# A change to a kernel

A Trainium2 kernel in raw Bass. Each change is traced through the code before it is run; then its result is given, and at the end why.

## The inputs

From the reference program:

~~~python
D_MODEL = 1024
BATCH = 1
SEQ = 512
DEPTH = 2
N_MIXERS = 2
N_DIFF_LAYERS = (DEPTH + 1) // 2
N_SWA_LAYERS = DEPTH // 2
DIFF_HEADS = 8
DIFF_HEAD_DIM = D_MODEL // DIFF_HEADS // 2
DIFF_Q_BLOCK = 128
SWA_Q_HEADS = 16
SWA_KV_HEADS = 4
SWA_GROUP = SWA_Q_HEADS // SWA_KV_HEADS
SWA_HEAD_DIM = D_MODEL // SWA_Q_HEADS
WINDOW = 128
SWA_BLOCK = WINDOW
ROPE_DIM = 64
ROPE_THETA = 10000.0
D_FF = 2816
CONV_WIDTH = 3
PLE_DIM = 256
EPS = 1e-6
DEPTH_2 = 1
CONV_CH = D_MODEL // 2
CONV_WIDTH_2 = 31
N_HEADS = 8
HEAD_DIM = 64
ATTN_WIDTH = N_HEADS * HEAD_DIM
D_FF_2 = ((8 * D_MODEL // 3 + 255) // 256) * 256
Q_BLOCK = 128
COL_SIZES = (2 * CONV_CH,
             ATTN_WIDTH,
             ATTN_WIDTH,
             ATTN_WIDTH,
             N_HEADS,
             D_MODEL,
             D_MODEL)
IN_COLS = sum(COL_SIZES)
COL_SPLITS = tuple(int(s) for s in np.cumsum(COL_SIZES)[:-1])
_drawn_inputs = setup_inputs
def setup_inputs(seed=0):
    out = dict(first_inputs(seed))
    for name, value in second_inputs(seed + 1).items():
        if name != "x":
            out[name + "_2"] = value
    return out
def setup_inputs(seed=0):
    import zlib
    import numpy as np
    out = dict(_drawn_inputs(seed))
    spreads = {}
    factors = {'ple_norm': 5.292,
     'swa_sinks': 8.0,
     'ffn_conv_b': 3.106,
     'g_mix_2': 5.589,
     'b_dw_2': 4.161,
     'g_conv_ln_2': 22.287,
     'b_conv_ln_2': 23.206,
     'g_q_2': 8.0,
     'g_k_2': 8.0,
     'g_ffn_2': 10.949}
    for name, (base, spread) in spreads.items():
        noise = np.random.default_rng([zlib.crc32(name.encode()), seed]).standard_normal(out[name].shape)
        drawn = base * np.exp(spread * noise) if base else spread * noise
        out[name] = __import__('jax').numpy.asarray(drawn.astype(out[name].dtype))
    for name, factor in factors.items():
        out[name] = (out[name] * factor).astype(out[name].dtype)
    return out
~~~

## The kernel

This version passes the check below. Parts that the changes do not touch are left out, as marked.

~~~python
from contextlib import ExitStack
import numpy as np
import concourse.bass as bass
from concourse import mybir
ALU = mybir.AluOpType
ACT = mybir.ActivationFunctionType
F32 = mybir.dt.float32
F32R = mybir.dt.float32r
I32 = mybir.dt.int32
AX = mybir.AxisListType.X
P = 128
T = 512
TB = T // P
# ... lines 14 to 19 left out
RAWS = 2
# ... lines 21 to 45 left out
SLAB0, BEFORE = {}, {}
_s, _count = 0, [0] * BANKS
for _name, _ns, _nt in STAGES:
    SLAB0[_name] = _s
# ... lines 50 to 54 left out
SLABS = _s
assert SLABS % RING == 0
JOIN = [("gate", m) for m in range(8)] + [("conv", q) for q in range(4)]
JOIN_SLAB, JOIN_TILE = {}, {}
# ... lines 59 to 97 left out
class Own:
    def __init__(self, eng, sem):
        self.eng, self.sem, self.n = eng, sem, 0
    def step(self, ins):
        ins.then_inc(self.sem, 1)
        self.n = self.n + 1
# ... lines 104 to 121 left out
    bank = banks[j % len(banks)]
    earlier = sum(banks[t % len(banks)] == bank for t in range(j))
    return bank, BEFORE[stage][bank] + earlier + i
def build(nc, xT, pT, posd, wts, par, con, lamd, outT):
    ctx = ExitStack()
    with ctx:
        def sb(name, shape, dt=F32):
            return ctx.enter_context(nc.sbuf_tensor(name, shape, dt))
        def sem(name):
            return ctx.enter_context(nc.semaphore(name))
        raw = sb("raw", [P, RAWS, D])
        whi = sb("whi", [P, RING, D], F32R)
        wlo = sb("wlo", [P, RING, D], F32R)
# ... lines 135 to 142 stand in the diff
        acc = sb("acc", [P, T])
        sq = sb("sq", [P, 2, T])
        cosT = sb("cosT", [P, T])
# ... lines 146 to 149 left out
        constR = sb("constR", [P, 3, P], F32R)
# ... lines 151 to 171 left out
        PS = ctx.enter_context(nc.psum_tensor("PS", [P, 8, T], F32))
# ... lines 173 to 187 left out
        def f32(a):
            return a.bitcast(F32)
# ... lines 190 to 200 left out
        OA = ar(5120, 8)
# ... lines 202 to 204 left out
        atmp, prob3, qraw3, OA3 = ar(0, 6), ar(0, 4), ar(2048, 2), ar(3072, 4)
        G, t3, gates = ar(0, 8), ar(4096, 2), ar(4096, 6)
        def join_gate_of(m):
            return gates[:, m, :] if m < 6 else sq[:, m - 6, :]
        apad = AR[:, 5120:5120 + CT * PADW].rearrange("p (c t) -> p c t", c=CT)
# ... lines 210 to 215 stand in the diff
        slab_done = sem("slab_done")
        tile_free = [sem(f"tile_free{n}") for n in range(BANKS)]
        par_in, con_in, pos_in, lam_in, p_in = (
# ... lines 219 to 226 left out
        vhi_ready, pad_ready = sem("vhi_ready"), sem("pad_ready")
        sin_ready, exchanged = sem("sin_ready"), [sem(f"exchanged{n}") for n in range(2)]
        swap_ready, rope_ready, qhi_ready, q_ready = (
            sem("swap_ready"), sem("rope_ready"), sem("qhi_ready"), sem("q_ready"))
        score_done, max_ready, exp_ready, prob_ready = (
            sem("score_done"), sem("max_ready"), sem("exp_ready"), sem("prob_ready"))
        trans_done, pthi_ready, pt_ready, pv_done, o_ready = (
            sem("trans_done"), sem("pthi_ready"), sem("pt_ready"), sem("pv_done"), sem("o_ready"))
# ... lines 235 to 237 left out
        obc_done, onorm_ready, ohi_ready, o_split = (
            sem("obc_done"), sem("onorm_ready"), sem("ohi_ready"), sem("o_split"))
# ... lines 240 to 252 left out
        chi_ready, c_split = sem("chi_ready"), sem("c_split")
        f_done, f_lin, f_exp, cum_ready, cchi_ready, cc_ready = (
            sem("f_done"), sem("f_lin"), sem("f_exp"), sem("cum_ready"), sem("cchi_ready"),
# ... lines 256 to 261 stand in the diff
        block = ctx.enter_context(nc.Block())
        NORMS = ["attn0", "ffn0", "ple0", "attn1", "ffn1", "ple1", "final", "mix", "ffn2"]
        SPLITS = [n for n in NORMS if n != "mix"]
        GAIN = {"attn0": ("attn_norm", 0), "attn1": ("attn_norm", 8), "ffn0": ("ffn_norm", 0),
                "ffn1": ("ffn_norm", 8), "ple0": ("ple_norm", 0), "ple1": ("ple_norm", 8),
                "final": ("both", 0), "ffn2": ("g_ffn", 0)}
        BUF = {"attn0": 0, "ffn0": 1, "ple0": 1, "attn1": 0, "ffn1": 1, "ple1": 1, "final": 0, "ffn2": 0}
        TAPS_A_TILE = 5
# ... lines 270 to 281 stand in the diff
            if kind == 2:
                lo, hi = max(qb - 1, 0), min(qb + 1, TB - 1)
                masks = [(qb - 1 - lo, 1)] * (qb > 0) + [(qb + 1 - lo, 2)] * (qb < TB - 1)
                return lo, hi - lo + 1, masks
            return 0, qb + 1, [(qb, 2)]
        SC0 = {1: 0, 2: 64, 3: 128}
# ... lines 288 to 294 stand in the diff
            p, r = (g + first) // 4, (g + first) % 4
            t, part, parts = {1: (2 * p - 2 + r // 2, r % 2, 2), 2: (p, r, 4),
                              3: (2 * p + r // 2, r % 2, 2)}[kind]
            return (t, part, parts) if t < NPROJ[kind] and part >= 0 else None
        PROJ = {1: "qk1", 2: "kq2", 3: "qk3"}
        AHEAD = {1: 1, 2: 2, 3: 1}
        HP = {1: 1, 2: 2, 3: 2}
        VALUES = {("v1", 0): (2, 3, 0, 1), ("v1", 1): range(TB), ("v2", 0): range(TB), ("v3", 0): range(TB)}
# ... lines 303 to 313 left out
        NPROJ = {1: 14, 2: 8, 3: 8}
# ... lines 315 to 340 left out
        def keys_of(buf, kind, g):
            v, half = buf.rearrange("p a t -> p (a t)"), g // GROUP % 2
            lo, n = {1: (1024 * half, 4), 2: (1536 * half, 6), 3: (2048 * (1 - half), 4 + 4 * half)}[kind]
            return v[:, lo:lo + n * 2 * P].rearrange("p (r c) -> p r c", c=2 * P)
        def row_of(kind, g, s, k):
            if kind == 1:
                return k
            qb = g % 4
            base = band(kind, qb - qb % 2)[0]
            return (3 if kind == 2 else 2 + 2 * (g // GROUP % 2)) * s + k - base
        def transposed(buf, kind, g, s):
            first, nb, _ = band(kind, g % 4)
# ... lines 353 to 357 left out
        def _(sp):
            def load(s, slot, freed):
                if freed is not None:
                    sp.wait_ge(lo_ready, freed)
                sp.dma_start(raw[:, slot, :], wts[s]).then_inc(raw_ready[slot], 16)
            for s in range(4):
                load(s, s % RAWS, s - 1 if s >= RAWS else None)
            def exchange(n):
                sp.wait_ge(sin_ready, n - 1)
                sp.wait_ge(rope_ready, n - 1)
                for to, of in ((0, 32), (32, 0), (64, 96), (96, 64)):
                    sp.dma_start(swap[to:to + 32, n % 2, :], qraw[of:of + 32, n % 2, :])\
                        .then_inc(exchanged[n % 2], 16)
            first = SLAB0["qk1"] + 6
            for s in range(4, (first + NPROJ[1] + 3) // 4 * 4):
# ... lines 373 to 379 stand in the diff
                bank, before = tile_of("down2.2", m // 4, m % 4)
                sp.wait_ge(tile_free[bank], before + 2)
                sp.dma_start(outT[:, m, :], X[:, m, :]).then_inc(out_stored, 16)
            sp.wait_ge(out_stored, 16 * KC)
        @block.gpsimd
        def _(pool):
            with pool.Fori(0, SLABS // 4) as i:
                for j in range(4):
                    pool.wait_ge(hi_ready, 4 * i + j + 1)
                    for c in (slice(0, D // 2), slice(D // 2, D)):
                        ins = pool.tensor_tensor(wlo[:, j, c], raw[:, j % RAWS, c],
                                                 f32(whi[:, j, c]), ALU.subtract)
                    ins.then_inc(lo_ready, 1)
        @block.tensor
        def _(pe):
            def mm(out, w, x, start, stop):
                return pe.matmul(out, w, x, start=start, stop=stop)
# ... lines 397 to 406 left out
            def tile(stage, i, j, hi, lo, nk, ready=None, halfway=None, first=0, end=None):
                s, slot, _ = slab_of(stage, i, j)
                bank, _ = tile_of(stage, i, j)
# ... lines 410 to 422 left out
            def norm_sum(norm):
                pe.wait_ge(sq_used, KC * (NORMS.index(norm) + 1))
                src, c = (R, TB) if norm == "mix" else (acc, 0)
# ... lines 426 to 428 left out
            def spread_norm(norm):
                pe.wait_ge(rcol_ready, NORMS.index(norm) + 1)
                src = {"mix": mixc[:, 0:TB], "final": mixc[:, TB:2 * TB]}.get(norm, rcol)
# ... lines 432 to 437 left out
            def tiles(stage, n, hi, lo, nk, ready, norm=None, lead=2, late=1,
# ... lines 439 to 442 left out
                for ks in (range(nk - late), range(nk - late, nk)):
                    for j in range(lead):
                        s, slot, _ = slab_of(stage, 0, j)
# ... lines 446 to 475 left out
            def values(stage, norm, slabs, width, parts, half=0, halfway=None):
                hi, lo, _ = split_of(norm)
                kk = KC // slabs
                for q in parts:
                    s, slot, _ = slab_of(stage, 0, half * slabs + q)
# ... lines 481 to 493 left out
            def project_qk(stage, norm, t, part=0, parts=1):
                hi, lo, _ = split_of(norm)
                s, slot, _ = slab_of(stage, 0, t)
# ... lines 497 to 505 left out
            def first_pair(stage, norm, meanwhile=None):
                hi, lo, ready = split_of(norm)
                for k in range(KC):
# ... lines 509 to 511 left out
                    for t in range(2):
                        s, slot, _ = slab_of(stage, 0, t)
# ... lines 514 to 516 left out
                        c = slice(k * P, k * P + P)
# ... lines 518 to 525 left out
                    pe.wait_ge(tile_free[bank], before + 2)
            def scores(kind, g):
                j, qb = g // 4, g % 4
# ... lines 529 to 541 stand in the diff
                for s in range(2):
                    n = SC0[kind] + 2 * g + s
                    back = {1: 2, 2: 4, 3: 3}[kind]
                    if n >= back:
                        pe.wait_ge(exp_ready, n - back + 1)
                    if kind == 2 and g == 1 and s == 1:
                        bank, before = tile_of("kq2", 0, 0)
                        pe.wait_ge(tile_free[bank], before + 2)
# ... lines 550 to 561 stand in the diff
                    if kind == 3:
                        h = 2 * j + s
                        mm(out, minusR[rows, h:h + 1].broadcast_to((64, P)), cc[rows, keys], False, False)
                for u in range(2):
                    for s, out in enumerate(outs):
                        rows = slice(64 * s, 64 * s + 64)
                        con = constR if u == 0 else constS
                        at = [block for block, _ in masks]
                        blocks = out.rearrange("p (b c) -> p b c", c=P)[:, at[0]:at[-1] + 1:2, :]
                        c = masks[0][1]
                        last = mm(blocks, con[rows, 0, :], con[rows, c:c + len(masks), :], False, u == 1)
                        if u == 1:
                            last.then_inc(score_done, 1)
# ... lines 575 to 586 left out
                                            source[:, k * P:k * P + P], ident)
                    last.then_inc(trans_done, 1)
            def outputs(kind, g):
# ... lines 590 to 596 stand in the diff
                vlo = Blo[1][:, 0:TB * nh * P].rearrange("p (k n c) -> p k n c", k=TB, n=nh)
                q0 = last_qb - 1
                spans = []
                for k in range(TB):
                    qs = [q for q in (q0, last_qb)
                          if band(kind, q)[0] <= k < band(kind, q)[0] + band(kind, q)[1]]
# ... lines 603 to 608 stand in the diff
                for n, (k, a, b, s) in enumerate(work):
                    head = {1: j, 2: 2 * (j // 4) + s, 3: 2 * j + s}[kind]
                    r, c = row_of(kind, g, s, k), (a - q0) * P
                    xs = [keys_of(buf, kind, g)[:, r, c:c + (b - a) * P] for buf in (pthi, ptlo)]
                    last = mm3(PS[:, 7, a * P:b * P], vhi[:, k, head, :], vlo[:, k, head, :],
                               xs[0], xs[1], n == 0, n == len(work) - 1)
                last.then_inc(pv_done, 1)
            def output_sums(h):
# ... lines 617 to 619 left out
                for q in range(4):
                    c = 4 * h + q
                    last = mm(PS[:, 6, c:c + 1], sq[:, h % 2, q * P:q * P + P], one, True, True)
# ... lines 623 to 634 left out
            def half_tile(stage, m, ks):
                s, slot, _ = slab_of(stage, 0, m // 2)
                first = 4 if stage == "o1b" else 0
# ... lines 638 to 640 left out
                for k in ks:
                    if m == 0:
                        pe.wait_ge(o_split, first + k + 1)
# ... lines 644 to 648 left out
            def attention(kind, norm, begin):
                steps = 4 * PAIRS[kind]
# ... lines 651 to 692 left out
            def gate_part(m, part):
                hi, lo, _ = split_of("final")
                s, slot, _ = slab_of("gb3", 0, m)
# ... lines 696 to 704 left out
            def head_sums(t):
                bank, _ = tile_of(*qk3(t))
# ... lines 707 to 711 left out
            def head_spread(t):
                bank, _ = tile_of(*qk3(t))
# ... lines 714 to 825 left out
            for q in range(4):
                s, slot, _ = slab_of("ao3", 0, q)
                two_tiles("ao3", s, slot, 2 * q, lambda k: pthi[:, k, :], lambda k: ptlo[:, k, :])
            for what, n in JOIN:
                s, slot, _ = slab_of("gc3", 0, JOIN_SLAB[what, n])
                first = JOIN_TILE[what, n]
# ... lines 832 to 851 left out
        def _(act):
            own = Own(act, act_step)
            def high(s, slot, half):
                act.wait_ge(raw_ready[slot % RAWS], 16 * half + 16)
                act.activation(whi[:, slot, :], raw[:, slot % RAWS, :], ACT.Copy)\
                   .then_inc(hi_ready, 1)
            def used(stage, i, j, more=True):
                s, slot, half = slab_of(stage, i, j)
# ... lines 860 to 862 left out
            def replaced(stage, j):
                s, slot, half = slab_of(stage, 0, j)
# ... lines 865 to 902 left out
            def values(stage, halves, slabs, width):
                for hf in halves:
                    for q in range(slabs):
                        if (stage, hf) == ("v1", 0) and q == slabs - 1:
                            used(stage, 0, q, False)
                        elif hf or (stage == "v3" and q >= 2):
# ... lines 909 to 916 stand in the diff
                            outs = [(Bhi[1][:, :].rearrange("p (k n) -> p k n", k=TB)
                                     [:, t, hf * T:hf * T + T], PS[:, bank, :])]
                        else:
                            outs = padded(stage, Bhi, PS[:, bank, 0:width], t)
                        for out, src in outs:
                            col = (mixc if stage == "v3" else rcol)[:, t:t + 1]
                            last = act.activation(out, src, ACT.Copy, scale=col)
                        last.then_inc(vhi_ready, 1)
            def swap_halves(stage, t, n):
                used(stage, 0, t, False)
                bank, _ = tile_of(stage, 0, t)
                if n >= 2:
                    act.wait_ge(rope_ready, n - 1)
                for to, of in ((0, 32), (32, 0), (64, 96), (96, 64)):
# ... lines 931 to 954 left out
            def prob_high(kind, g):
                blocks = band(kind, g % 4)[1]
                for s in range(HP[kind]):
                    n = PB0[kind] + HP[kind] * g + s
                    act.wait_ge(trans_done, n + 1)
                    if g // GROUP >= 2:
                        act.wait_ge(pv_done, PV0[kind] + g // GROUP - 1)
                    act.activation(transposed(pthi, kind, g, s), PS[:, 2 + n % 2, 0:blocks * P]
                                   .rearrange("p (k q) -> p k q", k=blocks), ACT.Copy)\
                       .then_inc(pthi_ready, 1)
            def evacuate(kind, j):
# ... lines 966 to 971 stand in the diff
                    act.wait_ge(osum_done, h - 1)
                act.activation(sq[:, h % 2, :], OA[:, h, :], ACT.Square).then_inc(osq_ready, 1)
# ... lines 974 to 976 left out
            def normed_high(h):
                act.wait_ge(onorm_ready, h + 1)
                act.activation(normed_halves(h)[0], OA[:, h, :], ACT.Copy, scale=gs[:, 0:1])\
                   .then_inc(ohi_ready, 1)
            def attention(kind):
                steps = 4 * PAIRS[kind]
# ... lines 983 to 987 left out
                for g in range(steps):
                    begun, halfway = finished(kind, g - 1), finished(kind, g - 2)
                    if g + 1 < steps:
                        exps(kind, g + 1)
                    if kind == 3 and begun is not None:
                        head_square(begun)
                    prob_high(kind, g)
                    if kind == 3 and halfway is not None:
                        head_high(halfway)
                    if kind < 3 and begun is not None:
                        q_high(*place_of(kind, begun))
# ... lines 999 to 1005 stand in the diff
                    if kind == 1:
                        if g in OROOTS:
# ... lines 1008 to 1010 left out
                    if kind == 3 and begun is not None:
                        head_root(begun)
                    done = finished(kind, g)
                    if done is not None and kind == 1:
# ... lines 1015 to 1018 left out
                    if done is not None and kind == 2:
                        swap_halves(PROJ[kind], done, place_of(kind, done)[0])
                    if kind == 2 and halfway is not None:
                        replaced("kq2", halfway)
                    if done is not None and kind == 3:
# ... lines 1024 to 1033 stand in the diff
                n0 = l * FC
                for p, n in enumerate(PARTS):
                    stage = f"up{l}.{p}"
                    def body(i):
                        for pair in range(2):
# ... lines 1039 to 1047 left out
                            if l < 2:
                                act.wait_ge(conv_done, 2 * (n0 + q) + 1)
                                src = cv
                            else:
                                freed(stage, i, 2 * pair)
                                src = us
                            act.activation(us[:, 2 * pair, :] if l < 2 else cv[:, 2 * pair, :],
                                           src[:, 2 * pair, :], ACT.Silu).then_inc(silu_ready, 1)
                            act.wait_ge(act_ready, n0 + q + 1)
                            act.activation(chunks(Bhi[ABUF[l]])[:, 2 * i + pair, :], av[:, pair, :],
                                           ACT.Copy).then_inc(ahi_ready, 1)
# ... lines 1059 to 1063 left out
            def embedding(l, nxt):
                for q in range(2):
                    for m in range(4):
# ... lines 1067 to 1070 left out
                        bank, _ = tile_of(f"pp{l}", 0, 4 * q + m)
# ... lines 1072 to 1086 left out
            def split_p(l):
                act.wait_ge(p_in, 16 * l + 16)
                for k in range(2):
                    act.activation(qkhi[:, 0, k, :], PT[:, k, :], ACT.Copy).then_inc(phi_ready, 1)
# ... lines 1091 to 1170 left out
            act.activation(wfhi[:, :], cpar("w_f", 0, KC * 8), ACT.Copy).then_inc(phi_ready, 1)
# ... lines 1172 to 1193 left out
            def head_square(t):
                act.wait_ge(rope_ready, QT0[3] + t + 1)
# ... lines 1196 to 1221 left out
            ins.then_inc(cchi_ready, 1)
# ... lines 1223 to 1283 left out
        def _(dve):
# ... lines 1285 to 1288 left out
            def scaled(out, stage, i, j):
                bank, _ = tile_of(stage, i, j)
                tt(out, PS[:, bank, :], R[:, :], ALU.mult).then_inc(tile_free[bank], 1)
            def low(norm, m):
                if norm in GAIN:
# ... lines 1294 to 1297 left out
                    stt(chunks(Blo[b])[:, m, :], X[:, m, :], gain(name, col, m),
                        f32(chunks(Bhi[b])[:, m, :]), ALU.mult, ALU.subtract).then_inc(x_split, 1)
            def add_square(norm, m, slot):
                c = KC * NORMS.index(norm) + m
                dve.wait_ge(sq_ready, c + 1)
                tt(acc[:, :], acc[:, :], sq[:, slot, :], ALU.add).then_inc(sq_used, 1)
# ... lines 1304 to 1326 left out
            def residual(stage, norm):
                if norm:
                    clear_sum()
                def body(i):
                    for j in range(4):
# ... lines 1332 to 1334 left out
                        tt(X[:, m, :], X[:, m, :], PS[:, bank, :], ALU.add)\
# ... lines 1336 to 1339 left out
            def values_low(stage, halves, width):
                n0 = {"v1": 0, "v2": 2 * TB, "v3": 3 * TB}[stage]
                for hf in halves:
                    for n, t in enumerate(VALUES[stage, hf]):
                        bank, _ = tile_of(stage, 0, hf * TB + t)
                        dve.wait_ge(vhi_ready, n0 + hf * TB + n + 1)
                        if stage == "v1":
                            v = [b[:, :].rearrange("p (k n) -> p k n", k=TB)[:, t, hf * T:hf * T + T]
# ... lines 1348 to 1354 stand in the diff
                            col = (mixc if stage == "v3" else rcol)[:, t:t + 1]
                            ins = stt(out, src, col, f32(hi), ALU.mult, ALU.subtract)
                            if q == 0 and len(parts) == 2:
                                own.step(ins)
                        ins.then_inc(tile_free[bank], 1)
            def zero_padding(stage):
                nh = 4 if stage == "v2" else 8
                for b in (Bhi[1], Blo[1]):
                    v = b[:, 0:TB * nh * P].rearrange("p (k two c) -> p k two c", two=2, c=P)
                    for u in range(2):
                        dve.memset(f32(v[:, :, u, 64 - 64 * u:P - 64 * u]), 0.0).then_inc(pad_ready, 1)
            def rope(stage, t, n):
                bank, before = tile_of(stage, 0, t)
                b = n % 2
                dve.wait_ge(swap_ready, n + 1 if n < 2 else n - QT0[2] + 3)
                if n >= 2:
                    dve.wait_ge(q_ready, n - 1)
# ... lines 1372 to 1376 left out
                tt(qraw[:, b, :], qraw[:, b, :], swap[:, b, :], ALU.add).then_inc(rope_ready, 1)
            def rope_sin(t):
                n = t + 2
                done("qk1", 0, t)
                bank, _ = tile_of("qk1", 0, t)
                dve.wait_ge(q_ready, n - 1)
# ... lines 1383 to 1391 left out
            def q_low(n, b, which):
                dve.wait_ge(qhi_ready, n + 1)
                stt(qklo[:, b, which, :], qraw[:, n % 2, :], (QSCALE, 1.0)[which],
                    f32(qkhi[:, b, which, :]), ALU.mult, ALU.subtract).then_inc(q_ready, 1)
            def maxima(kind, g):
                nb = band(kind, g % 4)[1]
                for s in range(2):
                    n = SC0[kind] + 2 * g + s
                    dve.wait_ge(score_done, n + 1)
                    src, c = PS[:, score_bank(kind, n), 0:nb * P], n % 4
# ... lines 1402 to 1407 left out
                if kind == 2:
# ... lines 1409 to 1414 left out
                    dve.wait_ge(max_ready, SC0[2] + 2 * g + 2)
                    tt(sdiff[:, c:c + 2], nmax[:, c:c + 2], minus_sinks, ALU.subtract)\
                        .then_inc(sdiff_ready, 1)
            def normalise(kind, g):
# ... lines 1419 to 1426 left out
                if kind == 1:
# ... lines 1428 to 1432 left out
                    stt(pr[:, b + 1, :], pr[:, b + 1, :], rinv[:, c:c + 1], pr[:, b, :],
                        ALU.mult, ALU.add).then_inc(prob_ready, 1)
# ... lines 1435 to 1440 left out
            def prob_low(kind, g):
                blocks = band(kind, g % 4)[1]
# ... lines 1443 to 1448 left out
            def norm_output(h):
                dve.wait_ge(obc_done, h + 1)
                tt(OA[:, h, :], OA[:, h, :], PS[:, spread_bank(h), :], ALU.mult).then_inc(onorm_ready, 1)
            def normed_low(h):
                dve.wait_ge(ohi_ready, h + 1)
                hi, lo = normed_halves(h)
                stt(lo, OA[:, h, :], gs[:, 0:1], f32(hi), ALU.mult, ALU.subtract).then_inc(o_split, 1)
# ... lines 1456 to 1458 left out
            def output_variance(b):
                c = slice(4 * BATCHES[b][0], 4 * BATCHES[b][1])
# ... lines 1461 to 1463 left out
                stt(epsq[:, c], PS[:, 6, c], 1.0 / P, epsq[:, c], ALU.mult, ALU.add)\
                    .then_inc(ovar_ready, 1)
            def add_half(stage, m):
                if m % 2:
                    done(stage, 0, m // 2)
                else:
# ... lines 1470 to 1475 stand in the diff
                dve.wait_ge(ohi_ready, OP0[3 if src is OA3 else 2] + c + 1)
                tt(lo, src[:, c, :], f32(hi), ALU.subtract).then_inc(o_split, 1)
            def attention(kind):
                steps = 4 * PAIRS[kind]
                if kind == 2:
                    maxima(kind, 1)
# ... lines 1482 to 1485 left out
                for g in range(steps):
                    begun, halfway = finished(kind, g - 1), finished(kind, g - 2)
                    if kind == 3 and g and halfway is not None:
                        head_inverse(halfway)
                    if g + AHEAD[kind] < steps:
                        maxima(kind, g + AHEAD[kind])
                    if kind == 3 and begun is not None:
# ... lines 1493 to 1511 left out
                    if kind == 3 and halfway is not None:
                        head_low(halfway)
                    if kind == 1 and finished(1, g) is not None:
                        rope_sin(finished(1, g))
                    if kind == 1:
# ... lines 1517 to 1520 left out
                        if g in SPREAD:
                            norm_output(SPREAD[g])
# ... lines 1523 to 1530 stand in the diff
                for p, n in enumerate(PARTS):
                    stage = f"up{l}.{p}"
                    def body(i):
                        for pair in range(2):
# ... lines 1535 to 1538 left out
                            if l < 2:
                                for u in range(2):
# ... lines 1541 to 1545 left out
                                    stt(c[:, 0:T - 1], x[:, 1:T], conv_w[:, l, 2, u, bass.ds(q, 1)],
                                        c[:, 0:T - 1], ALU.mult, ALU.add).then_inc(conv_done, 1)
# ... lines 1548 to 1571 left out
            def embedding(l, nxt):
                factor(f"ple{l}")
                clear_sum()
                for m in range(KC + 2):
# ... lines 1576 to 1578 left out
                    if 1 <= m <= KC:
# ... lines 1580 to 1583 left out
                        tt(X[:, c, :], X[:, c, :], PS[:, 7, :], ALU.add).then_inc(ple_added, 1)
# ... lines 1585 to 1597 left out
            for m in range(KC):
                dve.wait_ge(sq_ready, m + 1)
                tt(acc[:, :], acc[:, :], first_square(m), ALU.add).then_inc(sq_used, 1)
# ... lines 1601 to 1644 left out
            dve.tensor_reduce(lam[:, 0:2], M, AX, ALU.add).then_inc(consts_ready, 1)
# ... lines 1646 to 1679 left out
            for m in range(KC + 1):
                if m < KC:
                    add_half("o1b", m)
                if m:
# ... lines 1684 to 1690 stand in the diff
                rope("kq2a", t, QT0[2] + t)
            for t in range(2):
                q_low(QT0[2] + t, 0, 1 - t)
            values_low("v2", (0,), 256)
            maxima(2, 0)
            normalise(2, 0)
            rope("kq2", 0, QT0[2] + 2)
            attention(2)
            output_low(OA, 7)
# ... lines 1700 to 1707 left out
            for m in range(KC):
                c = KC * NORMS.index("mix") + m
                dve.wait_ge(sq_ready, c + 1)
                tt(R[:, :], R[:, :], sq[:, m % 2, :], ALU.add).then_inc(sq_used, 1)
# ... lines 1712 to 1725 left out
            def final_norm():
                dve.wait_ge(rspread, NORMS.index("mix") + 1)
                for m in range(KC):
                    ins = stt(X[:, m, :], X[:, m, :], cpar("final_norm", m), PS[:, 7, :], ALU.mult, ALU.mult)
                ins.then_inc(r_ready, 1)
            queue = [(c + u, w) for c in (0, 2) for w in range(TAPS) for u in range(2)]
            def taps(n):
                for _ in range(min(n, len(queue))):
                    c, w = queue.pop(0)
                    src = apad[:, c, w:w + T]
# ... lines 1736 to 1738 left out
                    if w == 0:
                        ins = ts(out, src, k, cpar("b_dw", c), ALU.mult, ALU.add)
                    else:
                        dve.wait_ge(dve_tap[c], w)
                        ins = stt(out, src, k, sums, ALU.mult, ALU.add)
                    if w == TAPS - 1:
                        ins.then_inc(taps_done, 1)
                    else:
                        ins.then_inc(dve_tap[c], 1)
# ... lines 1748 to 1764 left out
            def head_scaled(t):
                done(*qk3(t))
                bank, _ = tile_of(*qk3(t))
                if t >= 2:
                    dve.wait_ge(q_ready, QT0[3] + t - 1)
# ... lines 1770 to 1793 left out
            def head_norm(t):
                bank, _ = tile_of(*qk3(t))
                dve.wait_ge(hspread, t + 1)
                dve.wait_ge(rope_ready, QT0[3] + t + 1)
                tt(qraw3[:, t % 2, :], qraw3[:, t % 2, :], PS[:, bank, :], ALU.mult)\
                    .then_inc(tile_free[bank], 1)
            def head_low(t):
                _, b, u = place_of(3, t)
                dve.wait_ge(qhi_ready, QT0[3] + t + 1)
                stt(qklo[:, b, u, :], qraw3[:, u, :], gs[:, 1 + u:2 + u], f32(qkhi[:, b, u, :]),
                    ALU.mult, ALU.subtract).then_inc(q_ready, 1)
# ... lines 1805 to 1813 left out
            ins.then_inc(cc_ready, 1)
# ... lines 1815 to 1842 left out
            def join_conv(q):
                done("gc3", 0, JOIN_SLAB["conv", q])
                for u in range(2):
# ... lines 1846 to 1851 left out
                    tt(G[:, m, :], G[:, m, :], t, ALU.add).then_inc(a_ready, 1)
# ... lines 1853 to 1888 left out
    at = [0]
# ... lines 1890 to 1892 left out
    def tiles(w, cols, nk=KC, rows=None):
# ... lines 1894 to 1929 left out
    for half in range(2):
# ... lines 1931 to 1969 left out
        lo, hi = PCOLS[name]
# ... lines 1971 to 2015 left out
~~~

## The check

Each version is built for the chip and then run in the instruction-level simulator with its race detector on. The run must end, and the outputs must be finite and agree with the reference within bounds. A version can fail by a data race, a semaphore race, a deadlock, NaN or inf, wrong values, a read of memory that it has not written, or a refusal by the build. The simulator fills memory that was never written with NaN and refuses most reads of bytes that still belong to an earlier tile.

## Change 1, to the kernel above

~~~diff
--- before.py
+++ after.py
@@ -135,8 +135,8 @@
         X = sb("X", [P, KC, T])
         Bhi = [sb(f"Bhi{n}", [P, KC * T], F32R) for n in range(2)]
         Blo = [sb(f"Blo{n}", [P, KC * T], F32R) for n in range(2)]
-        qkhi = sb("qkhi", [P, 2, 2, T], F32R)
-        qklo = sb("qklo", [P, 2, 2, T], F32R)
+        qk = sb("qk", [P, 2, 2, 2, T], F32R)
+        qkhi, qklo = qk[:, 0], qk[:, 1]
         pthi = sb("pthi", [P, 6, T], F32R)
         ptlo = sb("ptlo", [P, 6, T], F32R)
         R = sb("R", [P, T])
@@ -210,6 +210,8 @@
         cvo = ar(7296, 4)
         frow = AR[0:8, 3072:3072 + 3 * T].rearrange("p (n t) -> p n t", n=3)
         angs = ar(5120, 6)
+        stackq = Bhi[1][:, TB * T:].rearrange("p (b s t) -> p b s t", b=2, s=2)
+        stackk = Blo[1][:, :].rearrange("p (h l t) -> p h l t", h=4, l=2)
         raw_ready = [sem(f"raw_ready{n}") for n in range(RAWS)]
         hi_ready = sem("hi_ready")
         lo_ready = sem("lo_ready")
@@ -256,6 +258,9 @@
             sem("cc_ready"))
         hsum_done, hsq_ready, hroot_ready = sem("hsum_done"), sem("hsq_ready"), sem("hroot_ready")
         hinv_ready, hspread = sem("hinv_ready"), sem("hspread")
+        qstacked = [sem(f"qstacked{n}") for n in range(2)]
+        kstacked = [sem(f"kstacked{n}") for n in range(2)]
+        part_ready = sem("part_ready")
         dve_tap = [sem(f"dve_tap{c}") for c in range(CT)]
         dve_step, act_step = sem("dve_step"), sem("act_step")
         out_stored = sem("out_stored")
@@ -270,12 +275,13 @@
         TAPS_A_STEP = (3, 3, 2, 1)
         ABUF = {0: 0, 1: 0, 2: 1}
         PAIRS = {1: 8, 2: 8, 3: 4}
-        def padded(stage, B, src, t):
+        def padded(stage, B, src, t, low=False):
             nh = 4 if stage == "v2" else 8
             v = B[1][:, 0:TB * nh * P].rearrange("p (k n c) -> p k n c", k=TB, n=nh)[:, t]
             v = v.rearrange("p (n two) c -> p n two c", two=2)
             s = src.rearrange("p (n two c) -> p n two c", two=2, c=64)
-            return [(v[:, :, u, 64 * u:64 * u + 64], s[:, :, u, :]) for u in range(2)]
+            at = [64 * u if not low else 64 - 64 * u for u in range(2)]
+            return [(v[:, :, u, at[u]:at[u] + 64], s[:, :, u, :]) for u in range(2)]
         def band(kind, qb):
             if kind == 1:
                 return 0, TB, []
@@ -288,7 +294,7 @@
         PB0 = {1: 0, 2: 32, 3: 96}
         GROUP = 2
         PV0 = {1: 0, 2: 16, 3: 32}
-        OP0 = {1: 0, 2: 8, 3: 16}
+        OP0 = {1: 0, 2: 8, 3: 24}
         QT0 = {1: 0, 2: 16, 3: 26}
         def piece(kind, g):
             first = 7 if kind == 1 else 8
@@ -373,7 +379,40 @@
                 if first <= s < first + NPROJ[1]:
                     exchange(s - first + 2)
                 load(s, s % RAWS, s - 1)
-            with sp.Fori((first + NPROJ[1] + 3) // 4, SLABS // 4) as i:
+            def stack_keys(kb):
+                n = QT0[2] + 2 * kb
+                sp.wait_ge(q_ready, n + 1)
+                for s in range(2):
+                    rows = slice(64 * s, 64 * s + 64)
+                    for to in range(0, P, 64):
+                        sp.dma_start(f32(stackk[to:to + 64, 2 * kb + s, :, :]), f32(qk[rows, :, kb, 1, :]))\
+                            .then_inc(kstacked[kb], 16)
+            def stack_queries(j):
+                b = j % 2
+                sp.wait_ge(q_ready, QT0[2] + (1 if j == 0 else j + 2) + 1)
+                if j >= 2:
+                    sp.wait_ge(score_done, SC0[2] + 8 * (j - 1))
+                for s in range(2):
+                    rows = slice(64 * s, 64 * s + 64)
+                    for half in range(2):
+                        to = 64 * (half ^ s)
+                        sp.dma_start(f32(stackq[to:to + 64, b, s, :]), f32(qk[rows, half, b, 0, :]))\
+                            .then_inc(qstacked[b], 16)
+            begin, of_k, of_q = SLAB0["kq2a"] // 4 * 4, SLAB0["kq2a"], SLAB0["kq2"]
+            end = -(-(of_q + NPROJ[2] + 6) // 4) * 4
+            stacks = {of_k + 6: (stack_keys, 0), of_k + 7: (stack_queries, 0),
+                      of_q + 6: (stack_keys, 1)}
+            for j in range(1, 8):
+                stacks[of_q + j + 6] = (stack_queries, j)
+            with sp.Fori((first + NPROJ[1] + 3) // 4, begin // 4) as i:
+                for j in range(4):
+                    load(4 * i + j, j % RAWS, 4 * i + j - 1)
+            for s in range(begin, end):
+                load(s, s % RAWS, s - 1)
+                if s in stacks:
+                    stack, n = stacks[s]
+                    stack(n)
+            with sp.Fori(end // 4, SLABS // 4) as i:
                 for j in range(4):
                     load(4 * i + j, j % RAWS, 4 * i + j - 1)
             for m in range(KC):
@@ -529,13 +568,16 @@
                 b = j % 2
                 kb = j // 4 if kind == 2 else b
                 first, nb, masks = band(kind, qb)
-                if g == 0 and kind > 1:
+                if g == 0 and kind == 3:
                     pe.wait_ge(swapped_ready, 2)
                 if g == {2: 1, 3: 0}.get(kind):
                     all_values(kind)
-                if qb == 0:
-                    pe.wait_ge(q_ready, QT0[kind] + {1: 2 * j + 2, 2: 2 if j == 0 else j + 3,
-                                                     3: 2 * j + 2}[kind])
+                if qb == 0 and kind == 2:
+                    pe.wait_ge(qstacked[b], 64 * (j // 2 + 1))
+                    if j % 4 == 0:
+                        pe.wait_ge(kstacked[kb], 64)
+                elif qb == 0:
+                    pe.wait_ge(q_ready, QT0[kind] + 2 * j + 2)
                     if kind == 3 and j == 0:
                         pe.wait_ge(cc_ready, 1)
                 outs = []
@@ -550,12 +592,21 @@
                     rows, cols = slice(64 * s, 64 * s + 64), slice(qb * P, qb * P + P)
                     keys = slice(first * P, (first + nb) * P)
                     out = PS[:, score_bank(kind, n), 0:nb * P]
+                    if kind == 2:
+                        for half in range(2):
+                            mm(out, stackq[:, b, s, cols], stackk[:, 2 * kb + s, half, keys],
+                               half == 0, False)
+                        blocks = out.rearrange("p (b c) -> p b c", c=P)
+                        at, c = [block for block, _ in masks], masks[0][1]
+                        mm(blocks[:, at[0]:at[-1] + 1:2, :], constR[:, 0, :], constR[:, c:c + len(masks), :],
+                           False, True).then_inc(score_done, 1)
+                        continue
                     last = mm3(out, qkhi[rows, b, 0, cols], qklo[rows, b, 0, cols],
                                qkhi[rows, kb, 1, keys], qklo[rows, kb, 1, keys], True, kind == 1)
                     if kind == 1:
                         last.then_inc(score_done, 1)
                     outs.append(out)
-                if kind == 1:
+                if kind < 3:
                     return
                 for s, out in enumerate(outs):
                     rows = slice(64 * s, 64 * s + 64)
@@ -590,7 +641,9 @@
                 j, last_qb = g // 4, g % 4
                 heads = HP[kind]
                 pe.wait_ge(pt_ready, PB0[kind] + heads * (g + 1))
-                if last_qb == GROUP - 1 and OP0[kind] + j:
+                if kind == 2:
+                    pe.wait_ge(o_ready, OP0[2] + g // GROUP)
+                elif last_qb == GROUP - 1 and OP0[kind] + j:
                     pe.wait_ge(o_ready, OP0[kind] + j)
                 nh = {1: 8, 2: 4, 3: 8}[kind]
                 vhi = Bhi[1][:, 0:TB * nh * P].rearrange("p (k n c) -> p k n c", k=TB, n=nh)
@@ -603,6 +656,17 @@
                     if qs:
                         spans.append((len(qs) == 2, k, qs[0], qs[-1] + 1))
                 spans.sort(reverse=True)
+                if kind == 2:
+                    for s in range(2):
+                        head = 2 * (j // 4) + s
+                        for n, (_, k, a, b) in enumerate(spans):
+                            r, c = row_of(kind, g, s, k), (a - q0) * P
+                            out = PS[:, 7, 2 * P * s + c:2 * P * s + (b - q0) * P]
+                            for half, buf in enumerate((pthi, ptlo)):
+                                last = mm(out, vhi[:, k, head, :], keys_of(buf, kind, g)[:, r, c:c + (b - a) * P],
+                                          n == 0 and half == 0, n == len(spans) - 1 and half == 1)
+                    last.then_inc(pv_done, 1)
+                    return
                 work = [(k, a, b, 0) for _, k, a, b in spans]
                 if kind != 1:
                     work += [(k, a, b, 1) for _, k, a, b in reversed(spans)]
@@ -909,8 +973,8 @@
                             used(stage, 0, hf * slabs + q)
                     if hf == 0:
                         act.wait_ge(rcol_ready, 1 + NORMS.index({"v1": "attn0", "v2": "attn1", "v3": "mix"}[stage]))
-                        if stage != "v1":
-                            act.wait_ge(pad_ready, {"v2": 4, "v3": 8}[stage])
+                        if stage == "v3":
+                            act.wait_ge(pad_ready, 4)
                     for t in VALUES[stage, hf]:
                         bank, _ = tile_of(stage, 0, hf * TB + t)
                         if stage == "v1":
@@ -966,6 +1030,11 @@
                 act.wait_ge(pv_done, PV0[kind] + (j + 1) * (4 // GROUP))
                 act.activation((OA3 if kind == 3 else OA)[:, j, :], PS[:, 7, :], ACT.Copy)\
                    .then_inc(o_ready, 1)
+            def evacuate_part(e):
+                act.wait_ge(pv_done, PV0[2] + e + 1)
+                j, c = e // 2, slice(2 * P * (e % 2), 2 * P * (e % 2) + 2 * P)
+                act.activation(OA[0:64, j, c], PS[64:128, 7, 0:2 * P], ACT.Copy)
+                act.activation(OA[64:128, j, c], PS[0:64, 7, 2 * P:4 * P], ACT.Copy).then_inc(part_ready, 1)
             def output_square(h):
                 act.wait_ge(o_ready, h + 1)
                 if h >= 2:
@@ -999,7 +1068,9 @@
                     if kind == 2:
                         for c in OSPLIT.get(g, ()):
                             output_high(OA, c)
-                    if g % 4 == 0 and g:
+                    if kind == 2 and g % GROUP == 0 and g:
+                        evacuate_part(g // GROUP - 1)
+                    if kind != 2 and g % 4 == 0 and g:
                         evacuate(kind, g // 4 - 1)
                         if kind == 1:
                             output_square(g // 4 - 1)
@@ -1024,10 +1095,13 @@
                         used(*qk3(done))
                     if kind == 3 and g == steps - 1:
                         used("gb3", 0, 0)
-                evacuate(kind, PAIRS[kind] - 1)
+                if kind == 2:
+                    evacuate_part(steps // GROUP - 1)
+                else:
+                    evacuate(kind, PAIRS[kind] - 1)
             def output_high(src, c):
                 hi = pthi[:, c, :] if src is OA3 else chunks(Bhi[0])[:, c, :]
-                act.wait_ge(o_ready, (OP0[3] if src is OA3 else OP0[2]) + c + 1)
+                act.wait_ge(o_ready, OP0[3] + c + 1 if src is OA3 else OP0[2] + 2 * c + 2)
                 act.activation(hi, src[:, c, :], ACT.Copy).then_inc(ohi_ready, 1)
             def feed_forward(l, last=False):
                 root(f"ffn{l}")
@@ -1348,7 +1422,7 @@
                                  for b in (Blo[1], Bhi[1])]
                             parts = [(v[0], PS[:, bank, :], v[1])]
                         else:
-                            lo = padded(stage, Blo, PS[:, bank, 0:width], t)
+                            lo = padded(stage, Bhi if stage == "v2" else Blo, PS[:, bank, 0:width], t, stage == "v2")
                             hi = padded(stage, Bhi, PS[:, bank, 0:width], t)
                             parts = [(a, s, b) for (a, s), (b, _) in zip(lo, hi)]
                         for q, (out, src, hi) in enumerate(parts):
@@ -1470,6 +1544,15 @@
                     dve.wait_ge(half_done, m // 2 + (5 if stage == "o1b" else 1))
                 bank, _ = tile_of(stage, 0, m)
                 tt(X[:, m, :], X[:, m, :], PS[:, bank, :], ALU.add).then_inc(tile_free[bank], 1)
+            def add_parts(e):
+                j, c = e // 2, slice(2 * P * (e % 2), 2 * P * (e % 2) + 2 * P)
+                dve.wait_ge(part_ready, e + 1)
+                for s in range(2):
+                    rows = slice(64 * s, 64 * s + 64)
+                    ins = tt(OA[rows, j, c], OA[rows, j, c], PS[rows, 7, 2 * P * s:2 * P * s + 2 * P], ALU.add)
+                    if s == 0:
+                        own.step(ins)
+                ins.then_inc(o_ready, 1)
             def output_low(src, c):
                 hi, lo = ((pthi[:, c, :], ptlo[:, c, :]) if src is OA3 else
                           (chunks(Bhi[0])[:, c, :], chunks(Blo[0])[:, c, :]))
@@ -1523,8 +1606,12 @@
                         if g in OTILE:
                             add_half("o1a", OTILE[g])
                     if kind == 2:
+                        if g and g % GROUP == 0:
+                            add_parts(g // GROUP - 1)
                         for c in OSPLIT.get(g, ()):
                             output_low(OA, c)
+                if kind == 2:
+                    add_parts(steps // GROUP - 1)
             def feed_forward(l):
                 factor(f"ffn{l}")
                 n0 = l * FC
@@ -1684,7 +1771,6 @@
                     low_and_add("ffn0", m - 1, (m - 1) % 2)
             feed_forward(0)
             embedding(0, "attn1")
-            zero_padding("v2")
             factor("attn1")
             rope_tables()
             for t in range(2):
~~~

### Trace

1. The diff, in order.
- `qk` [P,2,2,2,T] replaces `qkhi` and `qklo`, which become views of it.
- `stackq` is Bhi[1] columns 2048 to 4095; `stackk` is all of Blo[1].
- New semaphores: `qstacked[2]`, `kstacked[2]`, `part_ready`.
- `padded` gains `low`. `OP0[3]` goes from 16 to 24.
- SP gains `stack_keys` and `stack_queries`, and its load loop is split in three.
- `scores` for kind 2: two K=128 matmuls plus one mask matmul. The `swapped_ready` wait stays for kind 3 only.
- `outputs` for kind 2: separate 256-column halves of bank 7, one per head.
- ACT: `pad_ready` counts change; `evacuate_part` is new; `output_high` waits for other counts.
- DVE: values low go into Bhi[1]; `add_parts` is new; `zero_padding("v2")` goes.

2. Shapes. `stackq`: 4096-2048 = 2048 = 2*2*512. `stackk`: 4096 = 4*2*512. `qk` has the bytes of the two old tensors, so space does not grow. v2 values take `0:TB*nh*P` = 4*4*128 = 2048 columns, so `stackq` starts just after them. Kind 2 no longer reads `vlo` from Blo[1].

3. Score algebra. For s=0, `to = 64*(half^s)` puts qhi on 0:64 and qlo on 64:128; for s=1 they are swapped. `stackk` holds [khi, klo] for that head on both partition halves. Matmul half 0 gives (qhi+qlo)·khi and half 1 gives (qhi+qlo)·klo. Nothing depends on the swap direction. The sum is the full product.

4. Masks. qb=0: masks [(1,2)]. qb=1: [(0,1),(2,2)], slice 0:3:2, c=1. qb=3: [(0,1)]. The slices match the old ones. The old form used 64 rows of constR and 64 of constS, fitting a swapped copy, so all 128 rows of constR give the same sum. The fill of constS is left out. Does dropping `swapped_ready` leave a read open? Kind 2 no longer reads constS, and kind 3 retains the wait. The line ordering the constR fill is not printed.

5. Values. For head u, hi goes to columns 64u and low to 64-64u, so each 128-column block is fully written and zeroes are unnecessary. ACT writes hi and DVE writes low after `vhi_ready`; `tile_free` comes after the last low part. In `outputs`, s=0 yields vhi·p on partitions 0:64 and vlo·p on 64:128, columns 0:256; s=1 yields them swapped in columns 256:512. `evacuate_part` copies PS[64:128, 0:256] to OA[0:64] and PS[0:64, 256:512] to OA[64:128]; `add_parts` adds the matching rows and columns. The result is correct.

6. Accumulation bits in bank 7. `spans.sort(reverse=True)` puts a two-block k first (for q0=0: k=1, columns 0:256), so the start matmul covers all 256 columns. The start of s=1 clears the bank's bits, not data, and the s=0 group has ended by then. The Trainium skill's PSUM page states that only bits are cleared. The s=0 sums survive.

7. Bank 7 ordering. With e = g//2, PE waits `o_ready` >= 8+e before outputs e. Kind 1 gives 8 increments and `add_parts` gives one per e. e=0: 8; e=1: 9 after add_parts(0); e=15: 23. After kind 2 the total is 24 = `OP0[3]`. ACT reads after `pv_done` 16+e+1, DVE after `part_ready` e+1, and PE after `o_ready`. No two engines hold the bank together. In each of the two new pairs, only the second instruction carries the signal consumers wait for; ACT and DVE queues are strict FIFO, and the passing `values` and `values_low` have this shape.

8. Could the `o_ready` wait lock? Outputs e also needs `pt_ready` through g=2e+1. add_parts(e-1) stands at DVE iteration 2e, and evacuate_part(e-1) at ACT iteration 2e, which waits only for outputs e-1. Both precede `prob_high` and `prob_low` of g=2e+1. The last add_parts(15) follows the loop, and evacuate_part(15) needs only outputs 15. No cycle shows.

9. `output_high(c)` waits 8+2c+2, meaning parts 2c and 2c+1 are in. It stands before the evacuation of its iteration; the old `evacuate(c)` was at g=4c+4, so `OSPLIT` has to name g >= 4c+5. add_parts(2c+1) is at DVE iteration 4c+4. DVE's `output_low` in a later iteration waits `ohi_ready`, which also covers the read of what DVE added.

10. Query stacking. Query j is n = 16+2+j, or 17 for j=0. The waits are `q_ready` 18 for j=0, 20 for j=1 and 26 for j=7, equal to the old PE waits. Keys: kb=0 waits 17, kb=1 waits 19 (n=18). Four DMAs add 64. Could `qstacked[0]` >= 64 be met by mixed increments? j=2 is issued only after `score_done` >= 72, hence after every j=0 score, which follows the full 64. `kstacked[kb]` is used once. Both counts are full completion.

11. Overwrites. `stackq` b is rewritten after `score_done` 64+8(j-1), which covers pair j-2. The `qk` slot of query 2 is rewritten at ACT g=4, after exps(2,4), whose scores waited `qstacked[1]` and followed the j=0 scores that waited `qstacked[0]`. The first stack write into Blo[1] waits `q_ready` 17, which depends on attn1 and so on every ple0 read. `split_p(1)` comes after all scores.

12. SP loops. Loads are continuous: up to `begin`, then `begin..end-1`, then `end//4` onward. `end` >= of_q+14, so the last key of_q+13 is inside. Can SP's wait starve the ring? Load of_q+j+6 waits for the split of slab of_q+j+4, whose slot was slab of_q+j's, already consumed. Until stack j is issued the next load is held; that slab of_q+j+7 is needed only in tile j+3's slot. `replaced("kq2", halfway)` for tile j is at ACT g=4j-3, and maxima(4j) is at DVE g=4j-2, so the stack is issued first. For j=1: 1 and 2. For j=7: 25 and 26. For the first stack, `q_low` for both kq2a tiles precedes `values_low` on DVE; ACT's matching order there is left out.

13. `pad_ready`: `zero_padding` gives 2*2 = 4 increments, now for v3 only, and ACT waits 4. Closed for printed waits.

14. Legality. ACT moves 64 partitions from start 64 to 0 and back. DVE `tt` has one PSUM input and one SBUF input. DMAs touch only SBUF, take partitions from dim 0, and have equal shapes [64,2,512] or [64,512], with f32 views on both sides.

15. Weighing. No fault appears on printed lines. The riskiest new access is the DMA-built stack read by PE, closed by `pe.wait_ge(qstacked[b], 64 * (j // 2 + 1))` together with SP's `score_done` wait. The remaining risk is a ring deadlock around of_k+6 in unprinted ACT order. The forecast is a pass.

Verdict before the run: it passes the check (chance of passing: 77 in 100).

### Result

The version deadlocked.

~~~text
DeadlockException: Deadlock detected!
simulate(): machine quiescent with 47 timeline(s) still parked — deadlock:
  core 0 I-12903: parked on SemWait { wait: SyncWait { sync_type: semaphore, id: 105, ant_name: Some("tile_free0"), wait_mode: sem_ge_imm, wait_value: Some(75), wait_reg: None }, receive_overhead_ns: 8 }
  core 0 I-16859: parked on SemWait { wait: SyncWait { sync_type: semaphore, id: 159, ant_name: Some("ohi_ready"), wait_mode: sem_ge_imm, wait_value: Some(25), wait_reg: None }, receive_overhead_ns: 7 }
  core 0 I-17466: parked on SemWait { wait: SyncWait { sync_type: semaphore, id: 103, ant_name: Some("lo_ready"), wait_mode: sem_ge_reg, wait_value: None, wait_reg: Some("SP_tmp_359") }, receive_overhead_ns: 0 }
  core 0 I-410: parked on SemWait { wait: SyncWait { sync_type: semaphore, id: 102, ant_name: Some("hi_ready"), wait_mode: sem_ge_reg, wait_value: None, wait_reg: Some("Pool_tmp_407") }, receive_overhead_ns: 35 }
[cut]
~~~

## Trying a fix

The message has `ohi_ready` parked at 25. The printed line that asks for it is DVE's `output_low(OA3, 0)`: `OP0[3]` + 0 + 1, with `OP0[3]` raised from 16 to 24. But `ohi_ready` counts one increment per chunk of the attention output: 8 for kind 1 and 8 for kind 2. `output_high(OA3, 0)` therefore brings it to 17, and the four chunks of kind 3 end at 20. Only `o_ready` gained 8, because `add_parts` signals twice per chunk. The waits on `tile_free0`, `lo_ready` and `hi_ready` are likely consequences; the list is cut. A repair has to separate the two counts. Restoring `OP0[3]` to 16 keeps every per-chunk count right, likely including any left-out `o_split` wait, and a second table carries 24 for `o_ready`.

~~~diff
--- before.py
+++ after.py
@@ -295,5 +295,6 @@
         GROUP = 2
         PV0 = {1: 0, 2: 16, 3: 32}
-        OP0 = {1: 0, 2: 8, 3: 24}
+        OP0 = {1: 0, 2: 8, 3: 16}
+        OREADY0 = {1: 0, 2: 8, 3: 24}
         QT0 = {1: 0, 2: 16, 3: 26}
         def piece(kind, g):
@@ -644,6 +645,6 @@
                 if kind == 2:
                     pe.wait_ge(o_ready, OP0[2] + g // GROUP)
-                elif last_qb == GROUP - 1 and OP0[kind] + j:
-                    pe.wait_ge(o_ready, OP0[kind] + j)
+                elif last_qb == GROUP - 1 and OREADY0[kind] + j:
+                    pe.wait_ge(o_ready, OREADY0[kind] + j)
                 nh = {1: 8, 2: 4, 3: 8}[kind]
                 vhi = Bhi[1][:, 0:TB * nh * P].rearrange("p (k n c) -> p k n c", k=TB, n=nh)
@@ -1102,5 +1103,5 @@
             def output_high(src, c):
                 hi = pthi[:, c, :] if src is OA3 else chunks(Bhi[0])[:, c, :]
-                act.wait_ge(o_ready, OP0[3] + c + 1 if src is OA3 else OP0[2] + 2 * c + 2)
+                act.wait_ge(o_ready, OREADY0[3] + c + 1 if src is OA3 else OREADY0[2] + 2 * c + 2)
                 act.activation(hi, src[:, c, :], ACT.Copy).then_inc(ohi_ready, 1)
             def feed_forward(l, last=False):
~~~

`output_low(OA3, c)` now waits for `ohi_ready` 17 + c, which `output_high(OA3, c)` supplies. PE and `output_high` still wait for `o_ready` from 24 on, after all 16 `add_parts`. No space or instruction is added. The risk is a left-out `o_ready` wait that uses `OP0[3]` or a plain old number and would now pass too early, or wrong values that the deadlock hid. The run got as far as kind 3 without a reported race, which favours a pass. Chance of passing: 84 in 100.

The patched version passed the check.

The run confirms that the split of the two counts cures the fault, as simulated and not run on a chip. It adds no order beyond what the change intended, and the stacked scores and split outputs stay. No other place to mend shows on the printed lines. That a left-out `o_split` wait uses `OP0[3]` was a guess at lines not shown, which the run does not settle. The three hunks were tested only together.

## Why change 1 failed

A wait for at least a count can end only if the program's increments add up to at least that count. That is arithmetic on the code. A chip would hang too: the Trainium skill's page on debugging hangs lists unsatisfiable semaphore waits as a cause. Before the change `o_ready` and `ohi_ready` both stood at 16 where kind 3 begins, so one constant could serve both.

The trace in hindsight. Step 9 stopped short. It said of DVE's `output_low` only that it "waits `ohi_ready`, which also covers the read", with no number. Step 7 had closed `OP0[3]` as 24 from the `o_ready` count alone, as if the constant served one semaphore. A recount of `ohi_ready` for the unchanged wait in `output_low` would have shown the hang before the run.

Step 12 placed `replaced("kq2", halfway)` at ACT g=4j-3, though the body of `finished` is not printed, so that position was asserted and not derived. Step 15 was false in saying that no fault appears on printed lines, since the wait in `output_low` is printed. It then named the slab ring near `of_k+6` as the remaining deadlock risk; the patched version keeps that schedule and completes. The recounts of `o_ready`, `q_ready` and `qstacked` in steps 7 and 10 hold.

To carry over. When a change alters a base constant because one semaphore gains increments, find every wait that uses the constant and recount each semaphore named there, including waits on lines the change leaves alone.
